# A change to a kernel

A Trainium2 kernel in raw Bass. Each change is traced through the code before it is run; then its result is given, and at the end why.

## The inputs

From the reference program:

~~~python
D_MODEL = 1024
BATCH = 1
SEQ = 512
DEPTH = 2
N_GROUPS = 4
GROUP_WIDTH = D_MODEL // N_GROUPS
D_MIX = N_GROUPS * GROUP_WIDTH
HEAD_DIM = 64
CHUNK = 64
EPS = 1e-6
MASK_VALUE = -1e30
MIN_POS = 1e-30
HA = GROUP_WIDTH // HEAD_DIM
DK_A = HEAD_DIM
DV_A = HEAD_DIM
HB = GROUP_WIDTH // HEAD_DIM
DK_B = HEAD_DIM // 2
DV_B = HEAD_DIM
GLA_GATE_RANK = 16
GLA_GATE_NORMALIZER = 16.0
HC = GROUP_WIDTH // HEAD_DIM
MLA_Q_RANK = 256
MLA_KV_RANK = 128
MLA_NOPE = 64
MLA_ROPE = 32
MLA_V = HEAD_DIM
ROPE_THETA = 10000.0
Q_BLOCK = 128
HD = GROUP_WIDTH // HEAD_DIM
DK_D = HEAD_DIM
DV_D = HEAD_DIM
GDN_CONV = 4
D_FF = 2816
FFN_CONV = 3
IN_SPLITS = (
    HA * DK_A, HA * DK_A, HA * DV_A, HA * DV_A,
    HB * DK_B, HB * DK_B, HB * DV_B, GLA_GATE_RANK, HB * DV_B,
    MLA_Q_RANK, MLA_KV_RANK, MLA_ROPE,
    HD * DK_D, HD * DK_D, HD * DV_D, HD, HD, HD * DV_D,
)
D_IN = sum(IN_SPLITS)
N_A_LAYERS = DEPTH // 2
N_B_LAYERS = DEPTH - N_A_LAYERS
MAIN_W = (3 * D_MODEL) // 4
def setup_inputs(seed=0):
    out = dict(first_inputs(seed))
    for name, value in second_inputs(seed + 1).items():
        if name != "x":
            out[name + "_2"] = value
    return out
def setup_inputs(seed=0):
    import zlib
    import numpy as np
    out = dict(_drawn_inputs(seed))
    spreads = {}
    factors = {'mla_q_norm_g': 2.733,
     'mem_2': 2.969,
     'a_norm_2': 8.0,
     'a_q_norm_2': 8.0,
     'a_k_norm_2': 8.0,
     'a_lambda_q1_2': 8.0,
     'a_lambda_k1_2': 6.183,
     'a_lambda_k2_2': 5.481,
     'a_subln_2': 8.0,
     'kv_norm_2': 8.0,
     'b_norm_2': 8.0,
     'mem_norm_2': 8.0,
     'mem_w_kv_2': 2.918,
     'mem_q_norm_2': 8.0,
     'mem_k_norm_2': 8.0}
    for name, (base, spread) in spreads.items():
        noise = np.random.default_rng([zlib.crc32(name.encode()), seed]).standard_normal(out[name].shape)
        drawn = base * np.exp(spread * noise) if base else spread * noise
        out[name] = jnp.asarray(drawn.astype(out[name].dtype))
    for name, factor in factors.items():
        out[name] = (out[name] * factor).astype(out[name].dtype)
    return out
~~~

## The kernel

This version passes the check below. Parts that the changes do not touch are left out, as marked.

~~~python
import numpy as np
import concourse.bass as bass
from concourse import mybir
from contextlib import ExitStack
F32 = mybir.dt.float32
F32R = mybir.dt.float32r
BF16 = mybir.dt.bfloat16
ACT = mybir.ActivationFunctionType
ALU = mybir.AluOpType
AX = mybir.AxisListType
P = 128
S = 512
D = 1024
KD = D // P
TT = S // P
DEPTH = 2
HEAD = 64
CH = 64
NCH = S // CH
LEVELS = (32, 16, 8, 4, 2, 1)
FF = 2816
NFF = FF // P
MEM = 256
EPS = 1e-6
NEG = -1e30
SLOT_BLOCKS = 16
RING = 4
ARENA = 56
STICK_CONST = 54
class Plan:
    def __init__(self):
        self.blocks = []
        self.units = []
        self.first = {}
    def unit(self, name, source, nk, pieces, rows=P, width=1):
        start = len(self.blocks)
        for k in range(nk):
            for w in range(width):
                mine = [(max(o - w * P, 0), c + max(w * P - o, 0), min(o + n, (w + 1) * P) - max(o, w * P))
                        for o, c, n in pieces if o < (w + 1) * P and o + n > w * P]
                self.blocks.append((source, k * P, rows, mine))
        self.first[name] = len(self.units)
        self.units.append((name, start, nk * width))
        return start
    def again(self, name):
        _, start, n = self.units[-1]
        self.first[name] = len(self.units)
        self.units.append((name, start, n))
    @property
    def slots(self):
        return -(-len(self.blocks) // SLOT_BLOCKS)
    def last_unit_of(self, slot):
        return max(i for i, (_, s, n) in enumerate(self.units)
                   if s < (slot + 1) * SLOT_BLOCKS and s + n > slot * SLOT_BLOCKS)
def cols(c, n=P):
    return [(0, c, n)]
def out_part(p, name, tiles):
    for i in range(KD):
        start = len(p.blocks)
        for k in tiles:
            p.blocks.append(("w_out", k * P, P, cols(P * i)))
        p.first[f"{name}{i}"] = len(p.units)
        p.units.append((f"{name}{i}", start, len(tiles)))
HGRN_UNITS = (("q", 0), ("q", 1), ("f", 0), ("i", 0), ("i", 1), ("f", 1), ("g", 0), ("g", 1))
HGRN_EARLY = 5
def layer_plan():
    p = Plan()
    p.unit("misc", "w_in", KD, [(0, 1536, 16), (32, 2992, 8), (64, 2192, 32)])
    for i in range(6):
        p.unit(f"d{i}", "w_in", KD, cols(2224 + P * i))
    for i in range(2):
        p.unit(f"dz{i}", "w_in", KD, cols(3000 + P * i))
    for n, i in HGRN_UNITS:
        p.unit(f"a{n}{i}", "w_in", KD, cols(256 * "qfig".index(n) + P * i))
    p.unit("bq", "w_in", KD, cols(1024))
    p.unit("bk", "w_in", KD, cols(1152))
    for i in range(2):
        p.unit(f"bv{i}", "w_in", KD, cols(1280 + P * i))
    for i in range(2):
        p.unit(f"cq{i}", "w_in", KD, cols(1808 + P * i))
    p.unit("ckv", "w_in", KD, cols(2064))
# ... lines 82 to 94 stand in the diff
    out_part(p, "outc", (4, 5))
    for j in range(NFF):
        p.unit(f"gate{j}", "ffn_w_gate", KD, cols(P * j))
        p.unit(f"up{j}", "ffn_w_up", KD, cols(P * j))
    for i in range(KD):
        p.unit(f"down{i}", "ffn_w_down", NFF, cols(P * i))
    return p
MAIN = 768
GATE = 8
def out_order(kind):
    return (6, 7, 0, 1, 2, 3, 4, 5) if kind == "diff" else tuple(range(KD))
def late_plan(kind):
    p = Plan()
    qk = (("q", "w_in", 0), ("k", "w_in", MAIN)) if kind == "diff" else (("k", "w_kv", 0), ("q", "w_in", 0))
    v = ("w_in", 2 * MAIN) if kind == "diff" else ("w_kv", MAIN)
    qm = 3 * MAIN if kind == "diff" else MAIN
    def values():
        for i in range(3):
            p.unit(f"v{i}", v[0], KD, [(0, v[1] + 256 * i, 256)], width=2)
            p.again(f"v{i}b")
    for n, source, c in qk:
        for i in range(6):
            at = c + P * i
            p.unit(f"{n}{i}", source, KD, [(0, at + HEAD, HEAD), (HEAD, at, HEAD)] if kind == "diff" and i >= 3 else cols(at))
        if kind == "stick" and n == "k":
            values()
    for i in range(2):
        p.unit(f"qm{i}", "w_in", KD, cols(qm + P * i))
    for i in range(2):
        p.unit(f"mk{i}", "mem_w_kv", KD, cols(P * i))
    p.unit("mv", "mem_w_kv", KD, [(0, 256, 256)], width=2)
    if kind == "diff":
        values()
    for i in range(GATE):
        p.unit(f"g{i}", "w_in", KD, cols(qm + 256 + P * i))
    for i in range(KD):
        start = len(p.blocks)
        p.blocks += [("w_out", k * P, P, cols(P * i)) for k in out_order(kind)]
        p.first[f"out{i}"] = len(p.units)
        p.units.append((f"out{i}", start, KD))
    return p
def laid_out(plan, sources):
    out = np.zeros((plan.slots, P, SLOT_BLOCKS * P), np.float32)
    for b, block in enumerate(plan.blocks):
        if block is None:
            continue
        name, row0, rows, pieces = block
        w = sources[name]
        for o, c, n in pieces:
            at = (b % SLOT_BLOCKS) * P + o
            out[b // SLOT_BLOCKS, :rows, at:at + n] = w[row0:row0 + rows, c:c + n]
    return out
CONST = {}
CONST_COLS = 0
for _n, _w in (("ident", P), ("ones", P), ("blk64", P), ("tri", P), ("until", CH),
               ("strict", CH), ("upper", CH), ("eye", P), ("blk16", CH), ("off32", CH), ("causal", P), ("sbmask", P), ("ropem", P), ("ropep", P),
               ("levels", 7 * CH), ("decay", 8 * CH), ("hm2", 2), ("hm4", 4), ("eps", 1), ("inv", 1), ("cosm", S), ("sinm", S)):
    CONST[_n] = (CONST_COLS, _w)
    CONST_COLS += _w
def level_masks():
    j, i = np.arange(CH)[:, None], np.arange(CH)[None, :]
    crosses = lambda h: (j // (2 * h) == i // (2 * h)) & (j % (2 * h) < h) & (i % (2 * h) >= h)
    return [j == i] + [crosses(h) for h in LEVELS]
def decay_sums():
    s, t = np.arange(CH)[:, None], np.arange(CH)[None, :]
    def to_middle(h):
        middle = t // (2 * h) * (2 * h) + h
        return np.where(t < middle, (s > t) & (s < middle), (s >= middle) & (s <= t))
    return [to_middle(h) for h in LEVELS] + [s <= t, s > t]
def constants():
    c = np.zeros((P, CONST_COLS), np.float32)
    def put(name, a):
        o, w = CONST[name]
        a = np.asarray(a, np.float32)
        c[:a.shape[0], o:o + w] = a
    i, j = np.arange(P)[:, None], np.arange(P)[None, :]
    same = lambda n: i // n == j // n
    put("ident", i == j)
    put("ones", np.ones((P, P)))
    put("blk64", same(64))
# ... lines 175 to 317 left out
class Chip:
# ... lines 319 to 369 left out
    def t_r(self, i):
        return self.arena_r[i]
# ... lines 372 to 394 left out
class Stream:
    def __init__(self, chip, plan, slot_of, loaded=0):
        self.chip, self.plan, self.slot_of, self.loaded = chip, plan, slot_of, loaded
# ... lines 398 to 431 left out
    def units(self, *names):
        return self.plan.first[names[0]], self.plan.first[names[-1]] + 1
SPLIT_BLOCKS = 4
class Split:
    def __init__(self, chip, stream, u0, u1, tiles, group=0, head=(), whole=0):
        self.chip, self.stream, self.tiles, self.head = chip, stream, tiles, head
# ... lines 438 to 467 left out
    def scalar(self, act, u):
        self.scalar_chunks(act, len(list(self.until(0, u))))
# ... lines 470 to 498 left out
def pairs_of(tile, first, n):
    return [(tile(first + 2 * i), tile(first + 2 * i + 1)) for i in range(n)]
# ... lines 501 to 505 left out
def split_passes(chip, pe, split, bank, b0, k, nk, parts):
    w_hi, w_lo = split.block(pe, b0 + k)
    hi, lo = parts
# ... lines 509 to 516 left out
def split_product_steps(chip, pe, split, u, rhs, each=None):
# ... lines 518 to 524 left out
def split_product(*args, **more):
    for _ in split_product_steps(*args, **more):
        pass
def product_steps(chip, pe, stream, u, rhs, m=P, each=None):
# ... lines 529 to 540 left out
def product(*args, **more):
    for _ in product_steps(*args, **more):
# ... lines 543 to 549 left out
class Meanwhile:
    def __init__(self, chip, stream, u0, u1, evac, rhs, split=None, whole=99, parts=None):
        self.chip, self.stream, self.u0, self.u1, self.evac, self.rhs = chip, stream, u0, u1, evac, rhs
        self.split, self.first_split, self.parts = split, u0 + whole, parts
        self.made = self.emptied = u0
        self.walk = None
    def steps(self, pe):
        for u in range(self.u0, self.u1):
            if u < self.first_split:
                walk = product_steps(self.chip, pe, self.stream, u, self.rhs)
            else:
                made = (lambda k: pe.wait_ge(self.chip.sem("x_lo"), k + 1)) if u == self.first_split and self.rhs else None
                walk = split_product_steps(self.chip, pe, self.split, u, self.parts, each=made)
# ... lines 563 to 566 left out
    def tensor(self, pe, n=99, blocks=None):
        self.walk = self.walk or self.steps(pe)
        if blocks:
            for _ in range(blocks):
# ... lines 571 to 576 left out
    def scalar(self, act, n=99):
        for u in range(self.emptied, min(self.emptied + n, self.u1)):
            dense_evac(self.chip, act, self.evac[u - self.u0])
            self.emptied = u + 1
ALL = slice(0, P)
# ... lines 582 to 595 left out
def gather_square(chip, vec, v, k, sq, total, before=0):
# ... lines 597 to 599 left out
def gathered_sum(chip, pe, sq, total, before=0):
# ... lines 601 to 604 left out
def gathered_rstd(chip, act, order, r, sums=0):
    act.wait_ge(chip.sem("sums_ready"), sums + 2)
    order(act.activation(r, chip.psum[NORM_BANK], ACT.Ln, bias=chip.c("eps"), scale=1.0 / D))
    order(act.activation(r, r, ACT.Exp, scale=-0.5), chip.sem("rstd_ready"))
def norm_sum(chip, pe, i, sq, width=S):
# ... lines 610 to 614 left out
def norm_rstd(chip, act, order, n, r, count=KD, size=D, width=S):
# ... lines 616 to 618 left out
def rstd(chip, act, order, dst, bank, size, done, bias="eps"):
    order(act.activation(dst, bank, ACT.Ln, bias=chip.c(bias)[0:dst.shape[0]], scale=1.0 / size), chip.sem("t_used"))
    order(act.activation(dst, dst, ACT.Exp, scale=-0.5), done)
GROUP = 3
class Arrival:
    def __init__(self, chip, split, u0, gain, hi, lo, r, sq=None, added=None, plain=None):
        self.plain = plain
        self.chip, self.split, self.units = chip, split, [split.stream.plan.units[u] for u in range(u0, u0 + GROUP)]
# ... lines 627 to 629 left out
        chip = self.chip
# ... lines 631 to 641 left out
    def scalar(self, act, a):
        chip, split, sq = self.chip, self.split, self.sq
        ready = len(split.tiles) + len(split.head)
        if self.added:
            split.scalar_chunks(act, GROUP)
        for k in range(KD):
            if self.added:
                act.wait_ge(chip.sem("res_ready"), k + 1)
            act.activation(self.hi(k), chip.x(k), ACT.Copy, scale=self.gain(k)).then_inc(chip.sem("x_hi"), 1)
            if k == 0:
                split.scalar_chunks(act, GROUP)
            elif k <= GROUP:
                split.scalar_chunks(act, min(GROUP + k, ready))
            elif k == KD // 2:
                split.scalar_chunks(act, 2 * GROUP)
            if sq:
                if k >= len(sq):
                    act.wait_ge(chip.sem("sums_ready"), k - len(sq) + 1)
                act.activation(sq[k % len(sq)], chip.x(k), ACT.Square).then_inc(chip.sem("sq_ready"), 1)
            if self.plain:
                act.activation(self.plain(k), chip.x(k), ACT.Copy, scale=self.gain(k)).then_inc(chip.sem("f_ready"), 1)
        split.scalar_chunks(act, max(ready, GROUP + len(split.tiles)))
        if sq:
            norm_rstd(chip, act, a, 0, self.r)
        split.scalar(act, self.last)
    def vector(self, vec, v):
        chip, split = self.chip, self.split
# ... lines 669 to 699 left out
AQ, AQS, AF, AK, AI, AG = 17, 19, 21, 23, 25, 27
# ... lines 701 to 703 left out
def input_stage(chip, stream, l, added):
    nc = chip.nc
    chip.start(dense=7)
    early = HGRN_UNITS[:HGRN_EARLY]
    first = {"q": AQ, "f": AF, "g": AG, "i": AI}
    u0, u1 = stream.units("misc", "a%s%d" % early[-1])
# ... lines 710 to 712 left out
    dst += [chip.t(first[n] + i) for n, i in early]
    raw, cv, sq = ([chip.t(b + i) for i in range(n)] for b, n in ((DR, 6), (DC, 6), (DSQ, 4)))
    LO, SPLITS = 33, ((29, 30), (31, 32), (41, 42), (44, 49))
    hi, lo = chip.o_r, lambda k: chip.t_r(LO + k)
    split = Split(chip, stream, u0, u1, [(chip.t_r(i), chip.t_r(j)) for i, j in SPLITS], group=GROUP, head=pairs_of(chip.t_r, 50, 2))
    arrival = Arrival(chip, split, u0, lambda k: chip.s("pre_mix", k), hi, lo, r, sq if added else None, added, chip.h)
    with nc.Block() as block:
# ... lines 720 to 723 left out
        def _(act):
            a = Order(act, chip.sem("act_step"))
            arrival.scalar(act, a)
            for i in range(len(dst) + 1):
# ... lines 728 to 735 left out
                if gates <= i < len(dst) and early[i - gates][0] != "i":
                    n, e = early[i - gates]
# ... lines 738 to 801 left out
def delta_stage(chip, stream):
# ... lines 803 to 807 left out
    meanwhile = Meanwhile(chip, stream, u0, u1, evac, chip.h)
# ... lines 809 to 840 left out
    with nc.Block() as block:
# ... lines 842 to 845 left out
        def _(pe):
# ... lines 847 to 895 left out
            meanwhile.tensor(pe, blocks=3)
            for i in (0, 1):
                made(pe.matmul(fill(f"norm{i}"), chip.c("blk64"), sq[i], start=True, stop=True))
            meanwhile.tensor(pe, blocks=2)
# ... lines 900 to 919 left out
            meanwhile.tensor(pe, blocks=2)
            pe.wait_ge(chip.sem("kn_ready"), 4)
            gram(("gq0", "gq1"), k, q)
            meanwhile.tensor(pe, blocks=3)
            for e in range(2):
                pe.wait_ge(chip.sem("nt_ready"), e + 1)
                product("n", e, NT, IDENT)
                meanwhile.tensor(pe, blocks=2)
# ... lines 928 to 954 left out
            for e in range(2):
# ... lines 956 to 963 left out
                bank = fill(f"first{e}")
# ... lines 965 to 969 left out
            for e in range(2):
                after(f"corner{e}", f"first{e}")
# ... lines 972 to 990 left out
            for c in range(1, NCH - 1):
                t, zz = c // 2, c % 2
                meanwhile.tensor(pe, blocks=1)
# ... lines 994 to 1022 left out
            meanwhile.tensor(pe, blocks=2)
# ... lines 1024 to 1031 left out
            meanwhile.tensor(pe)
        @block.scalar
        def _(act):
# ... lines 1035 to 1064 left out
            meanwhile.scalar(act, 1)
# ... lines 1066 to 1082 left out
            meanwhile.scalar(act, 1)
# ... lines 1084 to 1087 left out
            meanwhile.scalar(act)
        @block.vector
        def _(vec):
# ... lines 1091 to 1136 left out
            for e in range(2):
                vec.wait_ge(chip.sem("nf_ready"), e + 1)
                bank, done = take(f"n{e}")
                free(tt(x8(N16[e]), x8(bank), over8("blk16"), ALU.mult), chip.sem("x16_ready"))
                tt(x8(C32[e]), x8(bank), over8("off32"), ALU.mult).then_inc(done, 1)
                free.turn()
                free(tt(x8(XT[e]), x8(N16T[e]), over8("levels"), ALU.add), chip.sem("xt_ready"))
            for e in range(2):
                copied(f"n2t_{e}", N2T[e])
            for e in range(2):
                vec.wait_ge(chip.sem("xt_ready"), e + 1)
                added(f"a{e}", XT[e])
                copied(f"n4t_{e}", N4T[e])
            vec.wait_ge(chip.sem("dcum_ready"), 2)
            for h in range(2):
                ring.emptied(vec, at[f"k{h}"])
            for e in range(2):
                free(tt(x8(KW[e]), x8(KP[e]), of(eb, e), ALU.mult), chip.sem("kb_ready"))
            v(tt(ekt, ekt, beta, ALU.mult))
            for e in range(2):
                ring.emptied(vec, at[f"a{e}"])
                added(f"b{e}", XT[e])
            for e in range(2):
                free(tt(x8(KP[e]), x8(KP[e]), of(ekt, e), ALU.mult), chip.sem("kt_ready"))
            for e in range(2):
                ring.emptied(vec, at[f"b{e}"])
                added(f"c{e}", XT[e])
            vec.wait_ge(chip.sem("kn_ready"), 4)
            for h in range(2):
                ring.emptied(vec, at[f"eb{h}"])
                free(tt(QE[h], q[h], EB[h], ALU.mult), chip.sem("q_ready"))
            for e in range(2):
                copied(f"mid{e}", MID[e])
            free(vec.memset(STATE[0][:, 0:2 * CH], 0.0))
            for zz in range(2):
                eye = chip.c("levels")[:, 0:CH].unsqueeze(1).unsqueeze(1).broadcast_to([P, TT, 2, CH])
                free(tt(ED[zz].rearrange("p (t h c) -> p t h c", t=TT, h=2), last_col(zz), eye, ALU.mult))
            free.turn()
            for e in range(2):
                ring.emptied(vec, at[f"c{e}"])
                added(f"d{e}", XT[e])
            for e in range(2):
                bank, done = take(f"first{e}")
                vec.tensor_copy(X16[e][:, 0:256], bank[:, 0:256]).then_inc(done, 1)
            for e in range(2):
                bank, done = take(f"f{e}")
                for zz in range(2):
                    rows = slice(64 * zz, 64 * zz + 32)
                    corner = x8(XT[e])[rows, :, 32:64]
                    ins = vec.tensor_copy(corner, bank[rows, 0:256].rearrange("p (x c) -> p x c", x=8))
                    v(ins, chip.sem("inv_ready"))
                vec.sem_inc(done, 1)
            for e in range(2):
                copied(f"w{e}", W[e])
            copied("wt1", WT[1])
            for zz in range(2):
                bank, done = take(f"pt{zz}")
                tt(PT[zz], ED[zz], bank, ALU.subtract).then_inc(done, 1)
            ring.emptied(vec, at["r0"])
            v(vec.tensor_copy(STATE[1][:, 0:2 * CH], R[0][:, 0:2 * CH]), chip.sem("state_ready"))
            ring.emptied(vec, at["r1"])
            for c in range(1, NCH - 1):
                t, zz, n = c // 2, c % 2, c + 1
                bank, done = take(f"s{c}")
                pair = slice(2 * CH * t, 2 * CH * (t + 1))
                nxt = slice(2 * CH * (n // 2), 2 * CH * (n // 2 + 1))
                tt(STATE[n % 2][:, nxt], bank[:, 0:2 * CH], R[zz][:, pair], ALU.add).then_inc(chip.sem("state_ready"), 1)
                vec.wait_ge(chip.sem("state_ready"), n)
                vec.sem_inc(done, 1)
            for e in range(2):
                ring.emptied(vec, at[f"u{e}"])
                bank, done = take(f"ws{e}")
                tt(VN[e], U[e], bank, ALU.subtract).then_inc(done, 1)
            vec.wait_ge(chip.sem("sq_ready"), 2)
            for zz in range(2):
                bank, done = take(f"o{zz}")
                tt(by_tokens(pair_view(DZ))[:, zz], bank.rearrange("p (t h c) -> p t h c", t=TT, h=2),
                   by_tokens(pair_view(DZ))[:, zz], ALU.mult).then_inc(done, 1)
            for zz in range(2):
                ring.emptied(vec, at[f"o{zz}"])
# ... lines 1217 to 1224 stand in the diff
    u0, u1 = stream.units(*names)
    hgrn = group < 2
    nh, dk = (2, 64) if hgrn else (4, 32)
    nj = nh // 2
    n = work
    if hgrn:
        q, k, f, sig_q = (chip.t(b + group) for b in (AQ, AK, AF, AQS))
        vT, gate = [chip.t(AI + group)], [chip.t(AG + group)]
        out, gain, masks = group, "hgrn_g", "hm2"
    else:
        q, k, f = chip.t(BQ), chip.t(BK), chip.t(n)
        vT, gate, sig_g = ([chip.t(b), chip.t(b + 1)] for b in (BV, BG, BGS))
        n += 1
        out, gain, masks = 2, "gla_g", "hm4"
    nl = len(LEVELS)
    D = chip.t(n, nl + 2).rearrange("p (l c) -> p l c", l=nl + 2)
    KD_TOK, F1, F2, STATE = (chip.t(n + nl + 2 + i) for i in range(4))
    LF_HI, LF_LO = chip.t_r(n + nl + 6), chip.t_r(n + nl + 7)
    n += nl + 8
    QM = [chip.t(n + i) for i in range(nh)]
    A = [chip.t(n + nh + j).rearrange("p (h c) -> p h c", h=2) for j in range(nj)]
    n += nh + nj
    SQ, OG, R = ([chip.t(n + nj * i + j) for j in range(nj)] for i in range(3))
    n += 3 * nj
    V_TOK = chip.t(n, nj).rearrange("p (t h d) -> p t h d", t=TT, h=nh)
    assert n + nj <= ARENA
    QE, KE = nl, nl + 1
    EARLY = (4, 5)
    LATE = (0, 1, 2, 3)
    VT, LFT = 0, nj
    E_EARLY, KDT, E_LATE, UPD = nj + 1, nj + 5, nj + 6, nj + 10
    DELTA = UPD + 2
    left = 2 if group == 0 else 0
    NORM = DELTA + left
    D_SQ, D_OUT, D_R = ([chip.t(b + h) for h in range(left)] for b in (DZS, DZ, 11))
    GRAMS = 4
    OUT = GRAMS * nj
    if hgrn:
        at = lambda i: chip.t_r(i)
        X_HI = [at(50 + i) for i in range(6)] + [chip.o_r(2), chip.o_r(3)]
        X_LO = [chip.o_r(4), chip.o_r(5), at(AF)] + [chip.h_r(k) for k in range(3, KD)]
        parts = lambda k: (X_HI[k], X_LO[k])
    if group == 0:
        first, more = [(46, 47), (48, 12), (5, 6), (7, 8), (9, 10), (AI, AQS)], []
        early = 2
    elif group == 1:
# ... lines 1271 to 1277 stand in the diff
    whole = GLA_WHOLE[group]
    split = None
    if first:
        pairs = lambda tiles: [(chip.t_r(i), chip.t_r(j)) for i, j in tiles]
        split = Split(chip, stream, g0 + whole, u1, pairs(first), head=pairs(more), whole=g0 + whole - u0)
    meanwhile = Meanwhile(chip, stream, g0, u1, evac, source, split, whole, parts)
    runs = iter(GLA_RUNS[group])
    parity = lambda c: slice(64 * (c % 2), 64 * (c % 2) + 64)
    chunk = lambda c: slice(c * CH, (c + 1) * CH)
    in_pair = lambda ap, j: ap[j].rearrange("p (t z c) -> p z t c", z=2, c=CH)
    by_pair = lambda bank: bank[:, :, 0:TT * CH].rearrange("p z (t c) -> p z t c", t=TT)
    with nc.Block() as block:
        @block.sync
        def _(sp):
            stream.loads(sp, u0, u1, split, whole=g0 + whole - u0)
        @block.tensor
        def _(pe):
            if not hgrn:
                product(chip, pe, stream, u0, lambda k: chip.t(MISC)[0:16, :])
            for j in range(nj):
                bank = chip.T.fill(pe)
                for t in range(TT):
                    ins = pe.transpose(bank[:, t * P:(t + 1) * P], vT[j][:, t * P:(t + 1) * P], chip.c("ident"))
                ins.then_inc(chip.sem("t_ready"), 1)
            def gram(bank, slot, x, y, j):
                for t in range(TT):
                    for h in range(2):
                        rows = slice((2 * j + h) * dk, (2 * j + h + 1) * dk)
                        for c in (2 * t, 2 * t + 1):
                            ins = pe.matmul(bank[parity(c), h, 256 * slot + t * CH:256 * slot + (t + 1) * CH],
                                            x[rows, chunk(c)], y[rows, chunk(c)], start=True, stop=True)
                return ins
            def diagonal(j):
                gram(chip.G.fill(pe), 0, k, q, j).then_inc(chip.sem("v_ready"), 1)
            def levels(j, pair):
                bank = chip.G.fill(pe)
                for slot, l in enumerate(pair):
                    ins = gram(bank, slot, D[:, l], D[:, l], j)
                ins.then_inc(chip.sem("v_ready"), 1)
            def dense():
                meanwhile.tensor(pe, blocks=next(runs))
            def decays(half):
                for quad in range(2):
                    if quad:
                        dense()
                    banks = [chip.T.fill(pe), chip.T.fill(pe)]
                    for i in range(2):
                        for part in (LF_HI, LF_LO):
                            for z in range(2):
                                c = 4 * quad + 2 * i + z
                                at = (c // 2) * P
                                ins = pe.matmul(banks[z][:, 256 * i:256 * (i + 1)], part[parity(c), at:at + P],
                                                chip.decay_r[parity(c), 256 * half:256 * (half + 1)],
                                                start=i == 0 and part is LF_HI, stop=i == 1 and part is LF_LO, skip_group_check=True)
                                if i == 1 and part is LF_LO:
                                    ins.then_inc(chip.sem("t_ready"), 1)
            dense()
            pe.wait_ge(chip.sem("q_ready"), 1)
            diagonal(0)
            dense()
            pe.wait_ge(chip.sem("lg_ready"), 1)
            bank = chip.T.fill(pe)
            for t in range(TT):
                ins = pe.transpose(bank[:, t * P:(t + 1) * P], F1[:, t * P:(t + 1) * P], chip.c("ident"))
            ins.then_inc(chip.sem("t_ready"), 1)
            dense()
            pe.wait_ge(chip.sem("t_used"), LFT + 1)
            decays(1)
            dense()
            bank = chip.T.fill(pe)
            pe.wait_ge(chip.sem("kd_ready"), 1)
            for t in range(TT):
                ins = pe.transpose(bank[:, t * P:(t + 1) * P], D[:, KE, t * P:(t + 1) * P], chip.c("ident"))
            ins.then_inc(chip.sem("t_ready"), 1)
            decays(0)
            dense()
            pe.wait_ge(chip.sem("xl_ready"), 2)
            levels(0, EARLY)
            pe.wait_ge(chip.sem("t_used"), KDT + 1)
            banks = [chip.T.fill(pe), chip.T.fill(pe)]
# ... lines 1358 to 1376 left out
                for pair in (EARLY, LATE[0:2], LATE[2:4]):
                    dense()
                    levels(j, pair)
            if nj == 1:
                dense()
            for j in range(nj):
                bank = chip.G.fill(pe)
                pe.wait_ge(chip.sem("state_ready"), NCH - 1)
                for c in range(NCH):
                    for h in (2 * j, 2 * j + 1):
                        v = slice(64 * (h % 2), 64 * (h % 2) + 64)
                        pe.matmul(bank[v, c % 2, (c // 2) * CH:(c // 2 + 1) * CH], STATE[:, chunk(c)], QM[h][:, chunk(c)],
                                  start=c < 2, stop=False, skip_group_check=True)
                dense()
                for h in range(left):
                    pe.matmul(chip.T.fill(pe), chip.c("blk64"), D_SQ[h], start=True, stop=True).then_inc(chip.sem("t_ready"), 1)
                pe.wait_ge(chip.sem("cut_ready"), j + 1)
                for t in range(TT):
                    for h in (2 * j, 2 * j + 1):
                        v = slice(64 * (h % 2), 64 * (h % 2) + 64)
                        for c in (2 * t, 2 * t + 1):
                            ins = pe.matmul(bank[v, c % 2, t * CH:(t + 1) * CH], V_TOK[parity(c), t, h, :],
                                            A[j][parity(c), h % 2, t * CH:(t + 1) * CH], start=False, stop=t == TT - 1,
                                            skip_group_check=True)
                ins.then_inc(chip.sem("v_ready"), 1)
            dense()
            for j in range(nj):
                pe.wait_ge(chip.sem("sq_ready"), j + 1)
                pe.matmul(chip.T.fill(pe), chip.c("blk64"), SQ[j], start=True, stop=True).then_inc(chip.sem("t_ready"), 1)
            meanwhile.tensor(pe)
        @block.scalar
        def _(act):
            a = Order(act, chip.sem("act_step"))
            if group != 1:
                act.preload_act_table_set(EXP_LN)
            if group == 1:
                split.scalar_chunks(act, 1)
            if hgrn:
                act.wait_ge(chip.sem("f_ready"), 2)
                act.activation(F1, F1, ACT.Ln).then_inc(chip.sem("ln_ready"), 1)
                act.activation(F2, F2, ACT.Ln, scale=2.0 ** 60).then_inc(chip.sem("ln_ready"), 1)
            else:
                bank = chip.dense.take(act)
                a(act.activation(F1, bank, ACT.Identity, bias=chip.s("gk_b")), chip.sem("dense_used"))
                a.tell(chip.sem("y_ready"))
                act.wait_ge(chip.sem("soft_ready"), 1)
                a(act.activation(F2, F2, ACT.Exp))
                act.activation(F2, F2, ACT.Ln, bias=1.0).then_inc(chip.sem("ln_ready"), 1)
            for j in range(nj):
                bank = chip.T.full(act, VT + j).rearrange("p (t h d) -> p t h d", t=TT, h=2)
                act.activation(V_TOK[:, :, 2 * j:2 * j + 2, :], bank, ACT.Copy).then_inc(chip.sem("t_used"), 1)
            if group != 1 and split:
                for i in range(KD if hgrn else 4):
                    hi_part(chip, act, i, source(i), parts(i)[0])
            if group == 0:
                split.scalar_chunks(act, 2)
            if group == 1:
                split.scalar_chunks(act, 10)
            if group == 2:
                if split:
                    split.scalar_chunks(act, 2)
                meanwhile.scalar(act, 1)
                if split:
                    split.scalar_chunks(act, 6)
            act.activation(LF_HI, chip.T.full(act, LFT), ACT.Copy).then_inc(chip.sem("silu_ready"), 1)
            if group == 0:
                split.scalar_chunks(act, 4)
            if not hgrn and not split:
                meanwhile.scalar(act, 1)
            def exponentials(first, half):
                lv = slice(0, 4) if half == 0 else slice(4, 8)
                for quad in range(2):
                    for z in range(2):
                        bank = chip.T.full(act, first + 2 * quad + z)
                        dst = D[:, lv, 4 * CH * quad:4 * CH * (quad + 1)].rearrange("p l (i z c) -> p l i z c", i=2, z=2)[:, :, :, z, :]
                        act.activation(dst, bank.rearrange("p (i l c) -> p l i c", i=2, l=4), ACT.Exp,
                                       scale=1.0 if hgrn else 1.0 / 16.0).then_inc(chip.sem("t_used"), 1)
            exponentials(E_EARLY, 1)
            meanwhile.scalar(act, 1)
            act.activation(KD_TOK, chip.T.full(act, KDT), ACT.Copy).then_inc(chip.sem("t_used"), 1)
            if group == 0:
                split.scalar_chunks(act, 6)
            exponentials(E_LATE, 0)
            meanwhile.scalar(act, 2 if hgrn else 3)
            for h in range(left):
                act.activation(D_R[h], chip.T.full(act, DELTA + h), ACT.Ln, bias=chip.c("eps"), scale=1.0 / 64.0).then_inc(chip.sem("t_used"), 1)
                act.wait_ge(chip.sem("t_used"), DELTA + h + 1)
                act.activation(D_R[h], D_R[h], ACT.Exp, scale=-0.5).then_inc(chip.sem("rstd_ready"), 1)
            for j in range(nj):
                bank = chip.G.full(act, OUT + j)
                act.activation(in_pair(SQ, j), by_pair(bank), ACT.Square).then_inc(chip.sem("sq_ready"), 1)
            for j in range(nj):
                act.activation(R[j], chip.T.full(act, NORM + j), ACT.Ln, bias=chip.c("eps"), scale=1.0 / 64.0).then_inc(chip.sem("t_used"), 1)
                act.wait_ge(chip.sem("t_used"), NORM + j + 1)
                act.activation(R[j], R[j], ACT.Exp, scale=-0.5).then_inc(chip.sem("rstd_ready"), 1)
            meanwhile.scalar(act)
        @block.vector
        def _(vec):
            v = Order(vec, chip.sem("vec_step"))
            tt, stt, ts = vec.tensor_tensor, vec.scalar_tensor_tensor, vec.tensor_scalar
            free, cut = Chain(v), Chain(v)
            if hgrn:
                lb, one_less = chip.lbc[:, group:group + 1], chip.lbc[:, 2 + group:3 + group]
                v(ts(f, f, one_less, lb, ALU.mult, ALU.add))
                free(ts(F1, f, 2.0 ** -60, None, ALU.max), chip.sem("f_ready"))
                free(ts(F2, f, 1e-30, 2.0 ** -60, ALU.max, ALU.min), chip.sem("f_ready"))
                if group == 1:
                    split.vector_chunks(vec, 1)
                free(ts(k, k, one_less, None, ALU.mult))
                free(ts(gate[0], gate[0], chip.s(gain), None, ALU.mult))
                v(stt(q, q, HEAD ** -0.5, sig_q, ALU.mult, ALU.mult), chip.sem("q_ready"))
                vec.wait_ge(chip.sem("ln_ready"), 2)
                v(tt(F1, F1, F2, ALU.add), chip.sem("lg_ready"))
            else:
                v.tell(chip.sem("q_ready"))
                vec.wait_ge(chip.sem("y_ready"), 1)
                v(stt(F2, F1, -1.0, F1, ALU.mult, ALU.min), chip.sem("soft_ready"))
                for j in range(nj):
                    free(stt(gate[j], gate[j], chip.s(gain), sig_g[j], ALU.mult, ALU.mult))
                vec.wait_ge(chip.sem("ln_ready"), 1)
                v(stt(F1, F1, 0.0, F2, ALU.min, ALU.subtract), chip.sem("lg_ready"))
            free(vec.memset(STATE[:, 0:CH], 0.0))
            if group != 1 and split:
                for i in range(apart):
                    lo_part(chip, vec, i, source(i), *parts(i))
            if split:
                split.vector_chunks(vec, early)
            vec.wait_ge(chip.sem("silu_ready"), 1)
            tt(LF_LO, chip.T.full(vec, LFT), LF_HI.bitcast(F32), ALU.subtract).then_inc(chip.sem("t_used"), 1)
            def select(j, n, slot, l):
                bank = chip.G.full(vec, GRAMS * j + n)[:, :, 256 * slot:256 * (slot + 1)].rearrange("p h (t c) -> p h t c", t=TT)
                dst = A[j].rearrange("p h (t c) -> p h t c", t=TT)
                mask = chip.c("levels")[:, l * CH:(l + 1) * CH].unsqueeze(1).unsqueeze(1).broadcast_to([P, 2, TT, CH])
                cut.turn()
                if n == 0:
                    cut(tt(dst, bank, mask, ALU.mult), chip.sem("v_used"))
                else:
                    cut(vec.copy_predicated(dst, mask.bitcast(mybir.dt.int32), bank), chip.sem("v_used") if slot else None)
            select(0, 0, 0, 0)
            if group == 0:
                vec.wait_ge(chip.sem("dense_ready"), 1)
                for i in range(apart, KD):
                    lo_part(chip, vec, i, source(i), *parts(i))
            elif split:
                split.vector_chunks(vec, len(split.chunks))
            vec.wait_ge(chip.sem("t_used"), E_EARLY + 4)
            free(tt(D[:, KE], D[:, KE], k, ALU.mult), chip.sem("kd_ready"))
            def weighed(l):
                h = LEVELS[l]
                halves = lambda ap: ap.rearrange("p (b z c) -> p b z c", z=2, c=h)
                x = halves(D[:, l])
                free(tt(x[:, :, 0, :], x[:, :, 0, :], halves(k)[:, :, 0, :], ALU.mult))
                free(tt(x[:, :, 1, :], x[:, :, 1, :], halves(q)[:, :, 1, :], ALU.mult), chip.sem("xl_ready"))
            for l in EARLY:
                weighed(l)
            for h in range(nh):
                free(stt(QM[h], q, chip.c(masks)[:, h:h + 1], D[:, QE], ALU.mult, ALU.mult))
            if group == 0:
                split.vector_chunks(vec, len(split.chunks))
            vec.wait_ge(chip.sem("t_used"), E_LATE + 4)
            for l in LATE[0:2]:
                weighed(l)
            for slot, l in enumerate(EARLY):
                select(0, 1, slot, l + 1)
            for l in LATE[2:4]:
                weighed(l)
            banks = [chip.T.full(vec, UPD), chip.T.full(vec, UPD + 1)]
# ... lines 1544 to 1571 left out
class Unit:
    def __init__(self, pairs, keys, values, rows, cols, mask=None, first=False, last=False, dst=None, lam=None, scale=1.0):
        self.pairs, self.keys, self.values, self.rows, self.cols = pairs, keys, values, rows, cols
        self.mask, self.first, self.last, self.dst, self.lam, self.scale = mask, first, last, dst, lam, scale
# ... lines 1576 to 1578 left out
class Attention:
    def __init__(self, chip, units, banks, work, stat, negated=False):
        self.chip, self.units, self.negated = chip, units, negated
# ... lines 1582 to 1601 left out
    def tensor(self, pe, meanwhile=None):
        chip, n = self.chip, len(self.units)
        evacs = []
        for i in range(n + self.lag + 2):
            if meanwhile:
                meanwhile.tensor(pe, i)
            if i < n:
# ... lines 1609 to 1613 left out
                parts = len(u.pairs[0])
                for part in range(parts):
                    for bank, pair in zip(banks, u.pairs):
                        q, k = pair[part]
                        ins = pe.matmul(bank[:, 0:u.keys], q, k, start=part == 0, stop=part == parts - 1 and not masked)
                        if part == parts - 1 and not masked:
# ... lines 1620 to 1633 left out
            if 0 <= i - self.lag - 2 < n:
                u = self.units[i - self.lag - 2]
                if u.first:
# ... lines 1637 to 1651 left out
    def scalar(self, act, a, meanwhile=None, table=None):
        chip, n = self.chip, len(self.units)
        front, back = Chain(a), Chain(a)
        for i in range(n + self.lag + 2):
            if meanwhile:
                meanwhile.scalar(act, i)
            if table and i == n + self.lag + 1:
                act.preload_act_table_set(table)
            alternate(self.exponentials(act, front, i) if i < n else iter(()), self.rest_scalar(act, back, i))
        front.turn()
        back.turn()
    def exponentials(self, act, c, i):
        chip, u = self.chip, self.units[i]
# ... lines 1665 to 1673 left out
        chip, n = self.chip, len(self.units)
# ... lines 1675 to 1686 left out
    def vector(self, vec, v, meanwhile=None):
        n = len(self.units)
        front, back = Chain(v), Chain(v)
        for i in range(n + self.lag):
            if meanwhile:
                meanwhile.vector(vec, i)
# ... lines 1693 to 1696 left out
        chip, u = self.chip, self.units[i]
# ... lines 1698 to 1718 left out
        chip, u, w = self.chip, self.units[i], self.prob[i % 4]
# ... lines 1720 to 1750 left out
def latent_stage(chip, stream):
# ... lines 1752 to 1755 left out
    PART = [chip.t(48 + k) for k in range(KD)]
    meanwhile = Meanwhile(chip, stream, ub, u1, [[(ACT.Copy, 1.0, part, ALL)] for part in PART], lambda k: chip.o(2 + k))
# ... lines 1758 to 1767 left out
    for i in range(2):
        values = [lambda b, h=2 * i + j: V_TOK[:, b, h, :] for j in range(2)]
        for t in range(TT):
# ... lines 1771 to 1775 left out
            units.append(Unit(pairs, keys, values, halves, mine, mask=chip.causal_b, first=t == 0, last=t == TT - 1, dst=chip.o(4 + i)))
    norms = Banks(chip.psum[2:4], chip.sem("pt_ready"), chip.sem("r_ready"))
    V = Banks(chip.psum[4:7], chip.sem("v_ready"), chip.sem("v_used"))
    chip.O = Banks(chip.psum[6:7], chip.sem("o_ready"), chip.sem("o_used"))
    attn = Attention(chip, units, chip.psum[4:6] + chip.psum[7:8], 29, STAT, negated=True)
    paced = lambda **does: Later(range(99)).on(**{n: (lambda job, f=f: f()) for n, f in does.items()})
    with nc.Block() as block:
# ... lines 1783 to 1786 left out
        def _(pe):
# ... lines 1788 to 1791 left out
            meanwhile.tensor(pe, 1)
# ... lines 1793 to 1801 left out
            meanwhile.tensor(pe, 1)
# ... lines 1803 to 1818 left out
            attn.tensor(pe, paced(tensor=lambda: meanwhile.tensor(pe, 1)))
        @block.scalar
        def _(act):
# ... lines 1822 to 1826 left out
            meanwhile.scalar(act, 1)
# ... lines 1828 to 1830 left out
            meanwhile.scalar(act, 1)
# ... lines 1832 to 1838 left out
            attn.scalar(act, a, paced(scalar=lambda: meanwhile.scalar(act, 1)))
# ... lines 1840 to 1899 left out
def glu_stage(chip, stream, added, late_dram=None):
    nc = chip.nc
    chip.start(dense=7)
# ... lines 1903 to 1907 left out
    split = Split(chip, stream, u0, u1, pairs_of(chip.t_r, W, 3), group=GROUP, head=pairs_of(chip.t_r, LO + 14, 3))
# ... lines 1909 to 1911 left out
    with nc.Block() as block:
# ... lines 1913 to 1921 left out
        def _(pe):
# ... lines 1923 to 1925 left out
            for u in range(down, u1):
                split_product(chip, pe, split, u, lambda k: (chip.t_r(HI + k), chip.t_r(LO + k)),
# ... lines 1928 to 1930 left out
        def _(act):
            a = Order(act, chip.sem("act_step"))
            arrival.scalar(act, a)
            for j in range(NFF + 2):
# ... lines 1935 to 1939 left out
                if j >= 2:
                    act.wait_ge(chip.sem("prod_ready"), j - 1)
                    hi_part(chip, act, KD + j - 2, chip.t(LO + j - 2), chip.t_r(HI + j - 2))
# ... lines 1943 to 1950 left out
        def _(vec):
# ... lines 1952 to 1954 left out
            for j in range(NFF + 2):
# ... lines 1956 to 1968 left out
                if j >= 2:
                    lo_part(chip, vec, KD + j - 2, chip.t(LO + j - 2), chip.t_r(HI + j - 2), chip.t_r(LO + j - 2))
# ... lines 1971 to 1977 left out
TWO_PI = 2.0 * np.pi
def two_pi_parts():
    parts, rest = [], TWO_PI
    for _ in range(3):
        e = np.floor(np.log2(rest))
        part = np.floor(rest / 2 ** (e - 7)) * 2 ** (e - 7)
        parts.append(float(part))
        rest -= part
    return parts + [float(rest)]
def parts_of_h(chip, kind, which):
    if kind == "diff":
        return lambda k: (chip.o_r(k), chip.h_r(k))
    if which == "kv":
        return lambda k: (chip.t_r(LG8 + k), chip.h_r(k))
    return lambda k: (chip.t_r(LSPLIT + k), chip.o_r(k))
# ... lines 1993 to 1999 left out
def late_project_stage(chip, stream, kind, layer, small_dram, pos_dram, mem_dram, work, added):
    nc = chip.nc
    chip.start(dense=6)
    chip.T = Banks(chip.psum[6:7], chip.sem("t_ready"), chip.sem("t_used"))
# ... lines 2004 to 2011 left out
    if diff:
        tiles = pairs_of(chip.t_r, LSPLIT, 4)
    else:
        tiles = [(chip.t_r(i), chip.t_r(i + 1)) for i in (LSPLIT + 8, LSIG, work + 3, work + 6)]
# ... lines 2016 to 2019 left out
    first = "a_norm" if diff else "kv_norm"
# ... lines 2021 to 2025 left out
    arrival = Arrival(chip, split, u0, lambda k: chip.s(first, k), lambda k: h_kv(k)[0], lambda k: h_kv(k)[1], r, xsq, added)
# ... lines 2027 to 2219 left out
    def scalar(self, act, i):
        self.walk("scalar", (i + 1) % 2)
# ... lines 2222 to 2239 left out
    chip.T = Banks(chip.psum[2:3], chip.sem("t_ready"), chip.sem("t_used"))
    chip.O = Banks(chip.psum[7:8], chip.sem("o_ready"), chip.sem("o_used"))
# ... lines 2242 to 2317 left out
def memory_units(chip, dst):
# ... lines 2319 to 2322 left out
    for i in range(2):
        values = [lambda b, h=2 * i + j: VM[:, b, h * HEAD:(h + 1) * HEAD] for j in range(2)]
        for t in range(TT):
            pairs = [[(chip.t(LQM + i)[rows, t * P:(t + 1) * P], KM[rows, i, :])] for rows in halves]
            units.append(Unit(pairs, MEM, values, halves, slice(t * P, (t + 1) * P), first=t == 0, last=t == TT - 1, dst=dst(i)))
# ... lines 2328 to 2330 left out
OUT_DIFF = (32, 33, 34, 35, 54, 55, 18, 19)
def diff_units(chip):
    VT = chip.t(LV, 6).rearrange("p (t c) -> p t c", t=TT)
    units = []
    for h in range(6):
        for t in range(TT):
# ... lines 2337 to 2341 left out
            units.append(Unit(pairs, keys, (lambda b, h=h: VT[:, b, h * P:(h + 1) * P]), ALL, slice(t * P, keys), mask=chip.causal_b,
                              first=t == 0, last=t == TT - 1, dst=chip.t(OUT_DIFF[h]), lam=chip.stat[:, 42:43]))
# ... lines 2344 to 2352 left out
    def scalar(self, act, i):
        self.does["scalar"](self.made(i - 1))
    def vector(self, vec, i):
        self.does["vector"](self.made(i - 1))
def diff_stage(chip, stream, layer, work):
# ... lines 2358 to 2360 left out
    ug = stream.plan.first["g0"]
# ... lines 2362 to 2370 left out
    split = Split(chip, stream, u0, u1, pairs_of(chip.t_r, LSPLIT, 4))
    v_chunks = 3 * 4
    v_made = [sum(V_STEPS[:i]) for i in range(n + 2)]
    chip.T = Banks(chip.psum[2:3], chip.sem("t_ready"), chip.sem("t_used"))
    chip.O = Banks(chip.psum[6:7], chip.sem("o_ready"), chip.sem("o_used"))
# ... lines 2376 to 2477 left out
def stick_stage(chip, work):
# ... lines 2479 to 2482 left out
    TMP, L, A = ([two(work + first + 2 * i) for i in range(n)] for first, n in ((0, 2), (4, 3), (10, 2)))
# ... lines 2484 to 2593 left out
def late_out_stage(chip, stream, kind, work, out):
    nc = chip.nc
    chip.start()
    chip.dense = Banks(chip.psum[0:2] + chip.psum[4:8], chip.sem("dense_ready"), chip.sem("dense_used"))
# ... lines 2598 to 2606 left out
    hi, lo = (lambda k: chip.t_r(k)), (lambda k: chip.t_r(KD + k))
    split = Split(chip, stream, u0, u1, pairs_of(chip.t_r, LSPLIT, 4) + pairs_of(chip.t_r, work + 2, 2), group=GROUP)
    first = [stream.plan.units[u] for u in range(u0, u0 + GROUP)]
    with nc.Block() as block:
# ... lines 2611 to 2621 left out
        def _(pe):
            banks = [chip.dense.fill(pe) for _ in first]
            for k in range(KD):
                pe.wait_ge(chip.sem("x_lo"), k + 1)
                for g, (bank, (_, b0, nk)) in enumerate(zip(banks, first)):
# ... lines 2627 to 2676 left out
def late_layer(chip, kind, layer, small_dram, pos_dram, mem_dram, w_dram, first_slot, added=None, out=None):
# ... lines 2678 to 2747 left out
        chip = Chip(nc, ctx)
# ... lines 2749 to 2799 left out
~~~

## The check

Each version is built for the chip and then run in the instruction-level simulator with its race detector on. The run must end, and the outputs must be finite and agree with the reference within bounds. A version can fail by a data race, a semaphore race, a deadlock, NaN or inf, wrong values, a read of memory that it has not written, or a refusal by the build. The simulator fills memory that was never written with NaN and refuses most reads of bytes that still belong to an earlier tile.

## Change 1, to the kernel above

~~~diff
--- before.py
+++ after.py
@@ -82,13 +82,14 @@
     for i in range(2):
         p.unit(f"bg{i}", "w_in", KD, cols(1552 + P * i))
     p.unit("gk", "gla_w_gk2", 1, cols(0), rows=16)
+    p.blocks += 3 * [None]
     out_part(p, "outad", (0, 1, 6, 7))
     p.unit("uqr", "mla_w_uq", 2, [(32 * h, 96 * h + 64, 32) for h in range(4)])
     for i in range(2):
         p.unit(f"uq{i}", "mla_w_uq", 2, [(64 * j, 96 * (2 * i + j), 64) for j in range(2)])
     for i in range(2):
         p.unit(f"uk{i}", "mla_w_ukv", 1, [(64 * j, 128 * (2 * i + j), 64) for j in range(2)])
-    p.blocks += 5 * [None]
+    p.blocks += 2 * [None]
     p.unit("uv0", "mla_w_ukv", 1, [(64 * h, 128 * h + 64, 64) for h in range(4)], width=2)
     p.again("uv1")
     out_part(p, "outb", (2, 3))
@@ -1217,8 +1218,8 @@
     chip.finish()
 GLA_RUNS = ((3, 5, 2, 2, 3, 2, 1, 3, 1, 4, 1, 2),
             (4, 5, 3, 2, 4, 3, 1, 4, 2, 4, 2, 2),
-            (3, 4, 2, 1, 3, 2, 1, 2, 2, 2, 2, 2, 1, 1, 1))
-GLA_WHOLE = (1, 0, 99)
+            (1, 3, 2, 1, 4, 3, 1, 3, 1, 3, 3, 3, 1, 1, 1))
+GLA_WHOLE = (1, 0, 2)
 def gla_stage(chip, stream, group, names, evac, work):
     nc = chip.nc
     chip.start()
@@ -1271,7 +1272,9 @@
         first, more = [(13, 14), (15, 16)], [(5, 6), (7, 8), (46, 47), (48, 12), (AQ, AQS), (AK, AI)]
         early = 9
     else:
-        parts, first, more, early = None, [], [], 0
+        parts = lambda k: (chip.t_r(41 + k), chip.t_r(45 + k))
+        first, more = [(33, 34), (35, 36), (37, 38), (12, 49), (50, 51), (52, 53)], []
+        early = 4
     source = chip.h if group == 0 else None if group == 1 else lambda k: chip.o((0, 1, 6, 7)[k])
     apart = 3 if group == 0 else 4
     g0 = u0 if hgrn else u0 + 1
~~~

### Trace

1. Inventory.
   - Hunk 1, plan: `p.blocks += 3 * [None]` after `gk`, and 5 becomes 2 before `uv0`.
   - Hunk 2: `GLA_RUNS[2]` now has new pacing and `GLA_WHOLE[2]` goes from 99 to 2.
   - Hunk 3: group 2 gets `parts` in tiles 41..48, six split pairs (33..38, 12, 49..53) and `early = 4`. Semaphores touched: `x_hi`, `x_lo`, the split's own, and dense.

2. Block numbers. misc 8, d 48, dz 16, a 64, bq/bk 16, bv 16, cq 16, ckv 8 and bg 16 sum to 208. `gk` is block 208, so 209 follow; +3 gives 212. outad takes 32 → 244, uqr 246, uq 250, uk 252, +2 gives 254. Before: 209+32+8+5 = 254. `uv0` stays at 254..255 inside slot 15, and `outb` still starts at 256. `laid_out` skips `None`. No unit spans the padding, so later layout is unchanged.

3. Split geometry. outad0 and outad1 are 212..219, whole. The six split units are 220..243, 24 blocks, which is six chunks at `SPLIT_BLOCKS = 4`. 220 is a multiple of 4, and slot edges 224 and 240 fall between units. Six pairs serve six chunks, so no pair is rewritten. `scalar_chunks` 2 then 6 and `vector_chunks` 4 then `len(split.chunks)` both reach six, if the counts are cumulative as their use in group 0 indicates.

4. Do the parts arrive? `range(KD if hgrn else 4)` makes four hi tiles, and `range(apart)` with `apart = 4` makes four lo tiles. The first split unit waits `x_lo` for k+1 = 1..4, matching four blocks. The condition `group != 1 and split` is now true on both engines. Index `(0,1,6,7)[k]` stays within 0..3.

5. Tile overlap. `work` for group 2 is not printed. The body takes 1+14+6+6+2 = 29 tiles. If work = 12: f 12, D 13..20, four singles 21..24, LF 25..26, QM 27..30, A 31..32, SQ 33..34, OG 35..36, R 37..38, V_TOK 39..40. The new lists fit that placement exactly: tile 12 is `f`, unused when not `hgrn`, and 41..53 lie beyond the body. This is an inference; the placement of BQ, BG, MISC and the latent inputs is not shown.

6. Under that placement, is SQ written over live split weights? Pairs 33..38 feed split units 2, 3 and 4. The runs accumulate 1,4,6,7,11,14,15,18,19,22,25,28,29,30,31. Unit 4 ends at block 20, inside dense call 10. ScalarE executes `meanwhile.scalar(act, 2 if hgrn else 3)`, waiting on units 2..4, before it writes SQ. It also waits on `chip.G.full(act, OUT + j)`, whose increment follows those matmuls; the Trainium skill's TensorE page says matmuls start and complete in program order. R comes later still. The OG write is unprinted but needs the output. Closed for SQ and R.

7. Call count. Seven dense calls are printed before the gap, then three in the pair loop for j=1, two in the output loop and one after it. Fifteen entries leave two for the gap; hgrn's twelve likewise leave two. No `StopIteration` shows.

8. Can early ScalarE evacuation stall? Its first `meanwhile.scalar(act, 1)` needs unit 0, four blocks, done at call 2. PE before that needs V_TOK transposes and `q_ready`, neither depending on later ScalarE work. Then chunks to six need loads only. VectorE's `early` = 4 waits for those, then `silu_ready`. Unit 1 finishes at call 5 (11 blocks), after `decays(1)`, and ScalarE asks for it after E_EARLY. The first split unit also starts there; its lo parts precede VectorE's silu wait.

9. Dense banks. ScalarE evacuates units 0..4 before the output wait, the same five as before. Unit 7 starts at block 28, now call 13; with two banks it would need unit 5's evacuation, which comes only at the end. That suspects a deadlock. The old runs sum to 29, so the old call 15 also entered unit 7, before the norm matmul ScalarE needs before its final evacuation. That state has the same five evacuations, so the passing schedule implies at least three banks, and then unit 7 needs only unit 4. Calls 13 and 14 add no new requirement. Units 5 and 6 need at most unit 4.

10. Unit 4's evacuation waits on call 10. PE before it depends on VectorE's `xl_ready` and bank releases, which need E_LATE, already executed by ScalarE. No cycle.

11. Weighing. The riskiest access is the split weights sharing SQ/OG/R, closed by the three evacuations and `G.full`. The remaining uncertainty is unseen tile residents in 41..53 and the split's load gating. The printed lines show no fault; the forecast is a pass.

Verdict before the run: it passes the check (chance of passing: 77 in 100).

### Result

The version deadlocked.

~~~text
DeadlockException: Deadlock detected!
simulate(): machine quiescent with 14 timeline(s) still parked — deadlock:
  Core 0: PE waits for ACT, ACT waits for PE.
  Core 0: PE is stuck at I-3864 (EventSemaphore, just before kernel.py:511): dense_used_1 (Sem186) is 6 and must be >= 7. ACT I-4009 (Activation, kernel.py:548) would add 1, but comes 6 instructions after I-3997, where ACT is stuck; 86 more instructions would add to it.
  Core 0: ACT is stuck
~~~

## Trying a fix

PE waits for `dense_used_1` >= 7 and it holds 6; the text on ACT's own wait is cut. Group 2's `gk` release and evacuations of 1, 1 and 3 units make 6. With two dense banks, likely, the ninth fill, unit 7, needs 7. The new `GLA_RUNS[2]` reaches block 29 in call 13, before output 0 that ACT's Square needs. Giving group 2 a non-empty `first` makes `split` true, so `if not hgrn and not split` drops an evacuation the old version had; step 9 missed that. A repair must evacuate unit 5 before Square. Restoring the dropped call would ask for unit 1 before E_EARLY, while PE finishes it only after `decays(1)`, whose second banks likely need those exponentials. The batch after E_LATE can take four instead.

~~~diff
--- before.py
+++ after.py
@@ -1461,5 +1461,5 @@
                 split.scalar_chunks(act, 6)
             exponentials(E_LATE, 0)
-            meanwhile.scalar(act, 2 if hgrn else 3)
+            meanwhile.scalar(act, 2 if hgrn else 4)
             for h in range(left):
                 act.activation(D_R[h], chip.T.full(act, DELTA + h), ACT.Ln, bias=chip.c("eps"), scale=1.0 / 64.0).then_inc(chip.sem("t_used"), 1)
~~~

ScalarE now releases units 0 to 5 before Square, so `dense_used` reaches 7 and unit 7 can start in call 13. Unit 5 ends in call 11, ahead of the outputs; the work before it needs VectorE and ScalarE results already issued, so no new cycle shows. The old version had also evacuated six units by this point, which covers their destinations. Unseen tile residents under the split weights and parts, which the deadlock may have hidden, remain the main risk. Chance of passing: 85 in 100.

The patched version passed the check.

The pass confirms that the missing release was the fault: with unit 5 evacuated before Square, PE and ScalarE no longer wait on each other; the patched version was not run on a chip. It cures the fault and keeps the new pacing, split and padding, none of which was tested alone. The try's "must evacuate unit 5 before Square" is too strict: by the printed order, a pacing that left unit 7 closed until PE had issued the norm matmuls would also break the cycle; that was not tried. The two dense banks, and the need of `decays(1)` for the exponentials, remain guesses at left-out lines. No other printed place needs mending.

## Why change 1 failed

Rule, from the code: in `gla_stage`, PE cannot refill a dense bank until ScalarE has evacuated its previous unit, and ScalarE evacuates only where its program calls for it. Before the change, `split` was None, so the extra `meanwhile.scalar(act, 1)` ran, and call 15 was the first to open unit 7. A chip would hang too: the Trainium skill's page on debugging hangs names unsatisfiable semaphore waits as a cause.

The trace in hindsight. Step 9 went wrong. It correctly saw that with two banks unit 7 needs unit 5's evacuation, then dismissed this with "the same five as before" and "the passing schedule implies at least three banks".

The passing kernel had six: `split` was None, so the `not split` line gave 1+1+1+3, plus `gk`, which makes 7. That satisfies unit 7's fill even with two banks, although its runs also enter unit 7 at call 15 (29 blocks). The guard is printed and no step visited it; listing every branch that tests `split` would have shown the lost evacuation and removed the argument for three banks.

Step 9 also treated call 13 as harmless, yet it stands before the output's `v_ready` increment. Step 10's "No cycle" stopped at unit 4, and step 11 weighed only tile reuse and load gating. The counts in steps 2, 3, 6 and 7 hold.

To carry over. When a change makes an optional object such as `split` present, list every branch that tests it and recount the evacuations each engine makes before its next cross-engine wait. Compare that count with the first block of each later unit in the new pacing, for the smallest bank ring the code allows.
